# A change to a kernel

A Trainium2 kernel in raw Bass. Each change is traced through the code before it is run; then its result is given, and at the end why.

## The inputs

From the reference program:

~~~python
D_MODEL = 1024
BATCH = 1
SEQ = 128
DEPTH = 2
DEC_BATCH = 1
DEC_SEQ = 512
PAST_LEN = 128
GRID_W = 64
H_A = 4
DK_A = 128
DV_A = 128
CONV_K = 3
CHUNK = 64
H_B = 4
DQK_B = 64
DV_B = 2 * DQK_B
H_C = 8
NOPE_C = 128
ROPE_C = 64
V_C = 128
Q_LORA = 384
KV_LORA = 256
D_FF = 2816
N_EXPERTS = 8
TOP_K = 2
D_FF_EXPERT = 1408
ROPE_BASE = 10000.0
Q_BLOCK = 128
EPS = 1e-6
EVEN_IN_SIZES = (H_A * DK_A, H_A * DK_A, H_A * DV_A, H_A * DV_A, H_A, H_A, H_A, H_A,
                 H_B * 2 * DQK_B, H_B * 2 * DQK_B, H_B * DV_B)
EVEN_IN = sum(EVEN_IN_SIZES)
ODD_IN = Q_LORA + KV_LORA + ROPE_C
kernel_name = 'hybrid_deltanet_diffattn_mla_dit_step'
f32 = jnp.float32
~~~

The reference program's inputs, by name, type and shape:

~~~text
x_prompt: float32 [1, 128, 1024]
x_sample: float32 [1, 512, 1024]
state_delta: float32 [1, 1, 2, 4, 128, 128]
cache_diff_k: float32 [1, 1, 4, 128, 128]
cache_diff_v: float32 [1, 1, 4, 128, 128]
cache_mla_ckv: float32 [1, 1, 128, 256]
cache_mla_krope: float32 [1, 1, 128, 64]
c: float32 [1, 1024]
c_ctx: float32 [1024]
mod_w: float32 [2, 1024, 6144]
mod_b: float32 [2, 6144]
norm_mix: float32 [2, 1024]
norm_ffn: float32 [2, 1024]
final_norm: float32 [1024]
ev_w_in: float32 [1, 1024, 3600]
ev_conv_w: float32 [1, 3, 1536]
ev_a_log: float32 [1, 2, 4]
ev_dt_bias: float32 [1, 2, 4]
ev_onorm: float32 [1, 128]
ev_lambda: float32 [1, 4, 64]
ev_subln: float32 [1, 128]
ev_w_out: float32 [1, 1024, 1024]
ffn_w_gu: float32 [1, 1024, 5632]
ffn_w_down: float32 [1, 2816, 1024]
od_w_in: float32 [1, 1024, 704]
od_q_norm: float32 [1, 384]
od_kv_norm: float32 [1, 256]
od_w_uq: float32 [1, 384, 1536]
od_w_ukv: float32 [1, 256, 2048]
od_w_out: float32 [1, 1024, 1024]
moe_router: float32 [1, 1024, 8]
moe_w_gu: float32 [1, 8, 1024, 2816]
moe_w_down: float32 [1, 8, 1408, 1024]
~~~

## The kernel

This version passes the check below. Parts that the changes do not touch are left out, as marked.

~~~python
from contextlib import ExitStack
import numpy as np
import concourse.bass as bass
from concourse import mybir
ALU = mybir.AluOpType
ACT = mybir.ActivationFunctionType
AX = mybir.AxisListType
F32 = mybir.dt.float32
U32 = mybir.dt.uint32
I32 = mybir.dt.int32
F32R = mybir.dt.float32r
P = 128
D = 1024
KD = D // P
MODS = 2 * 6 * D // 256
MOD_FIRST = 2 * D // 256
# ... lines 17 to 22 left out
H = 4
# ... lines 24 to 28 left out
WS = 5
# ... lines 30 to 32 left out
B32 = 32
NB = NT * H * (P // B32)
# ... lines 35 to 40 stand in the diff
X_BACK = 27
C_ID, C_ONE, C_TRI, C_NEG, C_LVL, C_ROT = 0, 128, 256, 512, 768, 768 + LEVELS * 256
C_IOTA = C_ROT + 128
C_EPS = C_IOTA + IT
# ... lines 45 to 48 left out
S_NORM, S_MODB, S_CONV = 0, 40, 136
# ... lines 50 to 54 left out
    def plan(self, stage, each, turns=1):
# ... lines 56 to 58 left out
    def use(self, stage, j, turn=0):
        before, per, _, _ = self.stages[stage]
        s = j % self.slots
        return s, turn * per[s] + before[s] + j // self.slots
class Steps:
    def __init__(self, eng, sem):
        self.eng, self.sem, self.n, self.off = eng, sem, 0, 0
    def did(self, ins):
        ins.then_inc(self.sem, 1)
        self.n += 1
    def sync(self):
        self.eng.wait_ge(self.sem, self.n + self.off)
    def then(self, ins):
        self.did(ins)
        self.sync()
# ... lines 74 to 78 left out
def spread(ap, axis, n):
    v = ap.unsqueeze(axis)
    shape = list(v.shape)
    shape[axis] = n
    return v.broadcast_to(shape)
# ... lines 84 to 96 left out
def program(nc, I, O):
    with ExitStack() as ctx:
        def sb(name, shape, dt=F32):
            return ctx.enter_context(nc.sbuf_tensor(name, shape, dt))
        def sem(name):
            return ctx.enter_context(nc.semaphore(name))
        with ExitStack() as plain:
            cst = plain.enter_context(nc.sbuf_tensor("cst", [P, CST], F32))
# ... lines 105 to 107 left out
            arena = plain.enter_context(nc.sbuf_tensor("arena", [P, 25600], F32))
# ... lines 109 to 115 left out
        xT = sb("xT", [P, KD * T])
# ... lines 117 to 125 left out
        rstd = sb("rstd", [P, T])
# ... lines 127 to 130 left out
        osd = sb("osd", [P, NT * H])
# ... lines 132 to 134 left out
        rows_dram = nc.dram_tensor("rows", ((ITEMS + 1) * IT, D), F32, kind="Internal").ap()
        tokw = dsm[:, 0, :, :, 0]
        ps = ctx.enter_context(nc.psum_tensor("ps", [P, 4, 1024], F32))
# ... lines 138 to 143 left out
        eps = cst[:, C_EPS:C_EPS + 1]
# ... lines 145 to 151 left out
        xc = xT[:, :].rearrange("p (k t) -> p k t", k=KD)
        tc = tmp[:, :].rearrange("p (k t) -> p k t", k=KD)
        qkvT, zT = chunks(0, 12, T), chunks(7680, 4, T)
# ... lines 155 to 160 stand in the diff
        oS = chunks(5120, NT, 512)
        sE, sM, sC, sDD = (tmp[:, i * 1024:(i + 1) * 1024] for i in range(4))
# ... lines 163 to 166 left out
        dD, dT1 = tmp[:, 2048:3072], tmp[:, 3072:4096]
# ... lines 168 to 174 stand in the diff
        def blocks_of(dram, d, g):
# ... lines 176 to 209 left out
        w_full = [sem(f"w_full{s}") for s in range(WS + 1)]
        ps_full = [sem(f"ps_full{s}") for s in range(4)]
        ps_free = [sem(f"ps_free{s}") for s in range(4)]
        end_full = [sem(f"end_full{s}") for s in range(4)]
        end_free = [sem(f"end_free{s}") for s in range(4)]
        act_step = sem("act_step")
        dve_step = sem("dve_step")
        consts_in, x_in, caches_in, mla_caches_in, state_in = (
# ... lines 218 to 224 stand in the diff
        x_init, eb_ready, diag_ready, xt_ready, pool_step = (
            sem(n) for n in ("x_init", "eb_ready", "diag_ready", "xt_ready", "pool_step"))
        z_out, z_in, x_ready, x_out, xc_in = ([sem(f"{n}{d}") for d in range(2)]
                                              for n in ("z_out", "z_in", "x_ready", "x_out", "xc_in"))
        cm_ready = [sem(f"cm_ready{lv}") for lv in (5, 6)]
# ... lines 230 to 235 stand in the diff
        hhi_ready, oh_ready, items_ready, sel_ready, silu_ready = (
            sem(n) for n in ("hhi_ready", "oh_ready", "items_ready", "sel_ready", "silu_ready"))
        hrow_ready, slot_ready, rows_dma, y_rows_out, rows_back, x_rows_in, xhi_ready, w_used = (
            sem(n) for n in ("hrow_ready", "slot_ready", "rows_dma", "y_rows_out", "rows_back", "x_rows_in", "xhi_ready", "w_used"))
        yg_in = [sem(f"yg_in{t}") for t in range(NT)]
        ya_ready, yc_ready, fsq_ready, out_ready = (
            sem(n) for n in ("ya_ready", "yc_ready", "fsq_ready", "out_ready"))
        dhi_ready, dlo_ready, lead_ready, left_ready, left_pool_ready = (
            sem(n) for n in ("dhi_ready", "dlo_ready", "lead_ready", "left_ready", "left_pool_ready"))
        ex_hi_ready, ex_lo_ready, ehi_ready, elo_ready = (
            sem(n) for n in ("ex_hi_ready", "ex_lo_ready", "ehi_ready", "elo_ready"))
        qkhi_ready, rope_lo_ready, oohi_ready, oolo_ready = (
            sem(n) for n in ("qkhi_ready", "rope_lo_ready", "oohi_ready", "oolo_ready"))
        hlo_ready, fhi_ready, flo_ready = sem("hlo_ready"), sem("fhi_ready"), sem("flo_ready")
        ahi_ready = sem("ahi_ready")
        whi_ready, wlo_ready, wlo_pool_ready = sem("whi_ready"), sem("wlo_ready"), sem("wlo_pool_ready")
        kv_out, state_out, mla_out, y_out = (sem(n) for n in ("kv_out", "state_out", "mla_out", "y_out"))
        astep = Steps(nc.scalar, act_step)
# ... lines 254 to 272 left out
        for b in range(MOD_END, MODS - MOD_FIRST):
            OMOD += [("mB", b)] + [("mA", b + 2)] * (b + 2 < MODS - MOD_FIRST)
        SCAN = [(0, 0), (1, 4), (2, 3), (3, 2), (4, 1)]
# ... lines 276 to 282 stand in the diff
                ("norm2", 1, 1), ("oi", 7, 1), ("mlan", 2, 1), ("uqn", HC, 1), ("uqr", 8, 1), ("kn", HC, 1),
                ("vv", NT + 1, 1), ("att1", len(plan_c), 1), ("oo", 4, 2),
                ("norm3", 1, 1), ("rt", 3, 1), ("ht", NT, 1), ("cnt", 1, 1), ("moe0", 4, 1),
                ("moe", len(ITEM), ITEMS)):
            R.plan(stage, each, turns)
# ... lines 288 to 290 left out
        def slot_use(stage, j, turn=0):
# ... lines 292 to 294 left out
        def filled(last, stage, j, turn=0):
            s, _, written, _ = slot_use(stage, j, turn)
            last.then_inc(written[s], 1)
        def freed(last, stage, j, turn=0):
            s, _, _, free = slot_use(stage, j, turn)
            last.then_inc(free[s], 1)
        def take(stage, j, turn=0):
# ... lines 302 to 305 left out
        def full(eng, stage, j, turn=0):
# ... lines 307 to 309 left out
        def done(eng, stage, j, turn=0):
# ... lines 311 to 337 left out
        def wuse(stage, j, turn=0):
# ... lines 339 to 345 left out
        def block(stage, j, turn=0):
# ... lines 347 to 349 left out
        def load(sync, stage, j, turn=0, expert=0):
            dram, size, each, _, _ = loads[stage]
# ... lines 352 to 367 left out
            else:
                src = dram[bass.ds(turn * each + j, 1), :, 0:size]
            sync.dma_start(wslot[s][:, 0:size], src.rearrange("a p n -> p (a n)")).then_inc(w_full[s], 16)
        def kn_lo(c):
            if c < 6:
                s, _ = wuse("oo", c // 2 % 2, c // 4)
                return wring_x[:, s, c % 2 * TK:(c % 2 + 1) * TK]
            base = (23808, 19968)[c - 6]
# ... lines 376 to 391 stand in the diff
                blocks_in(sync, 0)
# ... lines 393 to 457 left out
        def store_y(sync, half, turn):
            done(sync, "moe", ITEM.index(f"dn{half}"), turn)
            sync.dma_start(
                rows_dram[bass.ds(turn * IT, IT), half * 512:(half + 1) * 512].rearrange("(m p) c -> p m c", p=P),
                yrow[half]).then_inc(y_rows_out, 16)
        def expert_of(sync, item):
            return sync.value_load(item_expert[0:1, bass.ds(item, 1)], min_val=0, max_val=NE - 1)
        def mm(out, lhsT, rhs, first, last):
            return nc.tensor.matmul(out, lhsT, rhs, start=first, stop=last)
        def pe_linear(stage, j, turn, weights, source, n=HT, h_base=None):
# ... lines 468 to 470 left out
            for half in range(2):
                for k in range(nk):
                    if half == 0 and h_base is not None:
                        nc.tensor.wait_ge(h_ready, h_base + k + 1)
# ... lines 475 to 477 left out
        def pe_first(stage, chunks_, h_base):
            weights, slots = [cols(block(stage, c // 2), KD, 256, c % 2) for c in range(chunks_)], []
            for k in range(KD):
                nc.tensor.wait_ge(h_ready, h_base + k + 1)
# ... lines 482 to 493 left out
        def pe_lam():
            nc.tensor.wait_ge(consts_in, 16 * 4)
            nc.tensor.wait_ge(lam_ready, 1)
# ... lines 497 to 507 stand in the diff
            for j in range(2):
# ... lines 509 to 511 left out
        def dve_mod_cols(s, n):
            return nc.vector.tensor_tensor(
                modcol[:, bass.ds(n * 4, 4)].rearrange("p (k c) -> p k c", c=2),
                ps[:, s, 0:4].rearrange("p (k c) -> p k c", c=2),
                spread(wsm[:, bass.ds(n * 2 + S_MODB, 2)], 2, 2), ALU.add)
        def pe_mod():
            nc.tensor.wait_ge(crow_ready, 1)
# ... lines 519 to 532 stand in the diff
                m = (1, 4, 7, 10)[n]
                nc.vector.scalar_tensor_tensor(
                    modA[:, n, :, :], modcol[:, m * 16:m * 16 + 16].rearrange("p (k c) -> p k c", c=2), 1.0,
                    spread(wsm[:, S_NORM + n * 8:S_NORM + n * 8 + 8], 2, 2), ALU.add, ALU.mult
# ... lines 537 to 543 stand in the diff
                    freed(nc.vector.tensor_copy(mrow[:, j * 256:(j + 1) * 256], ps[:, s, 0:256]), "mod", j, i)
                for j in range(2):
                    s = full(dve, "mod", 2 + j, i)
                    freed(dve_mod_cols(s, i * 2 + j), "mod", 2 + j, i)
# ... lines 548 to 553 stand in the diff
            meanwhile()
            s = full(act, f"norm{n}", 0)
            astep.then(nc.scalar.activation(rstd[:, :].rearrange("p (b n) -> p b n", b=2), pair(s), ACT.Ln,
                                            bias=eps, scale=1.0 / D))
            freed(nc.scalar.activation(rstd[:, :], rstd[:, :], ACT.Exp, scale=-0.5), f"norm{n}", 0)
            if n < 4:
                m = (0, 3, 6, 9)[n]
                act.wait_ge(modA_ready, n + 1)
                for k in range(KD):
                    act.wait_ge(hs_ready, 8 * n + k + 1)
                    if n == 1:
                        for a, b, c in SEGS:
                            nc.scalar.activation(fh[0][:, k, a:b], hT[:, k, a:b], ACT.Identity,
                                                 bias=modcol[:, m * 16 + 2 * k + c:m * 16 + 2 * k + c + 1])
                    for a, b, c in SEGS:
                        last = nc.scalar.activation(hT[:, k, a:b], hT[:, k, a:b], ACT.Identity,
                                                    bias=modcol[:, m * 16 + 2 * k + c:m * 16 + 2 * k + c + 1])
# ... lines 571 to 583 stand in the diff
            for k in range(KD):
                for a, b, c in (SEGS if n < 4 else ((0, T, 0),)):
                    A = modA[:, n, k, c:c + 1] if n < 4 else wsm[:, S_NORM + 32 + k:S_NORM + 33 + k]
                    last = nc.vector.scalar_tensor_tensor(hT[:, k, a:b], xc[:, k, a:b], A, rstd[:, a:b],
                                                          ALU.mult, ALU.mult)
                last.then_inc(hs_ready, 1)
# ... lines 590 to 595 left out
        def act_colnorm(act, stage, groups, base, scale, squared=False):
# ... lines 597 to 599 left out
            for four in range(0, len(groups), 4):
                gs = range(four, min(four + 4, len(groups)))
                for g in gs:
                    s = full(act, stage, g)
                    last = nc.scalar.activation(tc[:, first[g], :].rearrange("p (b n) -> p b n", b=2), pair(s), ACT.Ln,
                                                bias=eps, scale=scale[g])
# ... lines 606 to 696 left out
        def act_even_in(act):
            for k in range(KD):
                act.wait_ge(h_ready, k + 1)
# ... lines 700 to 702 left out
            for c in range(12):
# ... lines 704 to 710 left out
                nc.scalar.activation(qkvT[:, c, 0:SEQ], cv[:, 0:SEQ], ACT.Silu)
                nc.scalar.activation(qkvT[:, c, SEQ:T], cv[:, SEQ + 1:T + 1], ACT.Silu).then_inc(qkv_ready, 1)
            for c in range(4):
# ... lines 714 to 719 stand in the diff
            nc.scalar.activation(dsm[:, 2, :, :, :].rearrange("p a t h -> p (a t h)"),
                                 dsm[:, 2, :, :, :].rearrange("p a t h -> p (a t h)"), ACT.Exp, scale=-1.0)
            nc.scalar.activation(wsm[:, S_ALOG:S_ALOG + 8], wsm[:, S_ALOG:S_ALOG + 8], ACT.Exp).then_inc(gate_e, 1)
            act.wait_ge(gate_e, 1)
            nc.scalar.activation(dsm[:, 2, :, :, :].rearrange("p a t h -> p (a t h)"),
                                 dsm[:, 2, :, :, :].rearrange("p a t h -> p (a t h)"), ACT.Ln,
                                 bias=ones[:, 0:1]).then_inc(gate_l, 1)
            act.wait_ge(qkv_ready, 12)
            act_colsquares(l2_groups)
            for c in range(8):
# ... lines 730 to 733 left out
                nc.scalar.activation(qkraw[:, c % 2, :].rearrange("p (b n) -> p b n", b=2), pair(s), ACT.Copy,
                                     scale=64 ** -0.5 if c < H else 1.0).then_inc(ps_free[s], 1)
        def dve_rope(st, raw_in, dst, s, prompt=True):
# ... lines 737 to 739 left out
            nc.vector.tensor_tensor(dst[:, SEQ:T], dst[:, SEQ:T], rtmp, ALU.add).then_inc(ps_free[s], 1)
        def dve_even_in(dve, st):
            dve_elo(dve, 2)
            dve_elo(dve, 3)
            for c in range(12):
# ... lines 745 to 747 left out
                if c:
                    dve.wait_ge(qkv_ready, c)
# ... lines 750 to 775 left out
            nc.vector.reciprocal(beta, beta).then_inc(g_ready, 1)
# ... lines 777 to 814 left out
                        done(nc.tensor, stage, at[("turn", i, 0)])
# ... lines 816 to 938 left out
        def pool_delta(pool):
# ... lines 940 to 953 left out
            nc.gpsimd.tensor_tensor(diag, diag, ident, ALU.add).then_inc(diag_ready, 1)
            for t in range(NT):
                pool.wait_ge(e_out, t + 1)
                for d in range(2):
                    nc.gpsimd.tensor_tensor(quad(DTs[:, t, :])[:, d, :, :], quad(dE[t % 2])[:, d, :, :],
                                            spread(beta[:, d, t, :], 2, P), ALU.mult).then_inc(eb_ready, 1)
# ... lines 960 to 972 left out
            pool.wait_ge(y_rows_out, 16)
            for t in range(NT):
                for n, lv in enumerate((5, 6)):
                    for d in range(2):
# ... lines 977 to 979 left out
                        nc.gpsimd.tensor_tensor(quad(dC[n])[:, d, :, :], quad(DTs[:, t, :])[:, d, :, :],
                                                spread(mask, 1, H), ALU.mult).then_inc(cm_ready[n], 1)
            pool.wait_ge(xt_ready, 2 * NT)
            pool.dma_start(Sst[1], I["state"]).then_inc(state_in, 16)
# ... lines 984 to 1069 left out
            last.then_inc(ps_full[s], 1)
        def pe_mod_a(stage, j, b):
# ... lines 1072 to 1078 stand in the diff
            filled(pe_mod_cols(b % 2, s), stage, jb)
        def act_mod_a(act, stage, j, b):
            s = full(act, stage, j)
            freed(nc.scalar.activation(mrow[:, (b % 2) * 256:(b % 2 + 1) * 256], ps[:, s, 0:256], ACT.Copy), stage, j)
        def act_mod_b(act, stage, j, b):
            s, n = full(act, stage, j), MOD_FIRST + b
            for i in range(2):
                last = nc.scalar.activation(modcol[:, n * 4 + 2 * i:n * 4 + 2 * i + 2], ps[:, s, 2 * i:2 * i + 2], ACT.Identity,
                                            bias=wsm[:, S_MODB + n * 2 + i:S_MODB + n * 2 + i + 1])
            freed(last, stage, j)
        def act_delta(act):
# ... lines 1090 to 1093 left out
            nc.scalar.activation(flat[6], flat[3], ACT.Exp).then_inc(decay_out, 1)
            act.wait_ge(kv_out, 32)
            def decays(t):
                act.wait_ge(e_in, t + 1)
                nc.scalar.activation(dE[t % 2], dE[t % 2], ACT.Exp).then_inc(e_out, 1)
# ... lines 1099 to 1130 left out
        def dve_delta(dve, st):
            s = full(dve, "cum", 0)
            nc.vector.tensor_copy(dsm[:, 2:4, :, :, :].rearrange("p i d t h -> p (i d t h)"), ps[:, s, 0:80]
                                  ).then_inc(ps_free[s], 1)
            done(dve, "cum", 0)
# ... lines 1136 to 1141 stand in the diff
                    last = nc.vector.tensor_tensor(E[:, d, :, :], quad(ps[:, s, :])[:, d, :, :],
                                                   spread(gcum[:, d, t, :], 2, P), ALU.subtract)
# ... lines 1144 to 1194 left out
            nc.vector.memset(Sst[0], 0.0).then_inc(s_zero, 1)
        def widen(dve, t):
            for d in range(2):
                if t in (0, NT - 1):
                    dve.wait_ge(xc_in[d], 16 * 8)
                nc.vector.tensor_tensor(
                    XTs[t % 2][:, d * 512:(d + 1) * 512].rearrange("p (h g c) -> p h g c", h=H, g=4),
                    spread(compact(t, d), 2, 4), spread(diag.rearrange("p (g c) -> p g c", g=4), 1, H), ALU.mult
# ... lines 1203 to 1209 stand in the diff
                S = Sst[min(i, 1)]
# ... lines 1211 to 1244 left out
                last.then_inc(ps_full[s], 1)
# ... lines 1246 to 1252 stand in the diff
                def scaled(out, inp, factor):
                    for d, t in enumerate(tiles):
                        last = nc.vector.tensor_tensor(quad(out)[:, d, :, :], quad(inp)[:, d, :, :],
                                                       spread(factor[:, d, t, :], 2, P), ALU.mult)
# ... lines 1257 to 1283 left out
                for d, t in again:
                    st.then(nc.vector.tensor_tensor(oS[:, t, :], oS[:, t, :], sO[:, d * 512:(d + 1) * 512], ALU.add))
                s = full(dve, "scan", step(i, 4))
                nc.vector.tensor_tensor(S, S, ps[:, s, :], ALU.add).then_inc(ps_free[s], 1)
# ... lines 1288 to 1290 left out
            st.then(nc.vector.tensor_tensor(sq, oF, oF, ALU.mult))
# ... lines 1292 to 1298 stand in the diff
                done(dve, "omod", OMOD.index(what))
# ... lines 1300 to 1306 left out
        def act_onorm(act):
# ... lines 1308 to 1314 stand in the diff
                if what == "mA":
# ... lines 1316 to 1324 left out
        def pe_out(stage):
            for turn in range(2):
                for j in range(4):
# ... lines 1328 to 1337 stand in the diff
            for a, b, at, grp in ((0, SEQ, 0, 0), (SEQ, HT, SEQ, 1), (HT, T, 512, 1)):
                xs = xT[:, bass.ds(c * T + a, b - a)]
                last = nc.vector.scalar_tensor_tensor(xs, ps[:, s, at:at + b - a],
                                                      modcol[:, bass.ds(c * 2 + (gate * 16 + grp), 1)], xs,
                                                      ALU.mult, ALU.add)
# ... lines 1343 to 1460 left out
        def pool_hlo(pool):
            for k in range(KD):
                pool.wait_ge(h_ready, 8 + k + 1)
# ... lines 1464 to 1523 left out
        def act_odd_qkv(act):
            scale = 192 ** -0.5
# ... lines 1526 to 1530 left out
            for c in range(4):
# ... lines 1532 to 1534 left out
                nc.scalar.activation(qraw[:, c % 2, :].rearrange("p (b n) -> p b n", b=2), pair(s), ACT.Copy,
                                     scale=scale).then_inc(ps_free[s], 1)
# ... lines 1537 to 1595 left out
        def pe_router():
            w, slots = block("rt", 0), [take("rt", i) for i in range(3)]
            for k in range(KD):
                nc.tensor.wait_ge(h_ready, 24 + k + 1)
# ... lines 1600 to 1618 left out
        def dve_router(dve, st):
# ... lines 1620 to 1639 left out
            nc.vector.tensor_tensor(oh, oh1, oh2, ALU.add).then_inc(oh_ready, 1)
# ... lines 1641 to 1672 left out
            nc.vector.tensor_copy(item_expert[0:1, ITEMS + 2:2 * ITEMS + 3], bigf[0:1, :]).then_inc(items_ready, 1)
# ... lines 1674 to 1803 left out
        def act_moe(act):
# ... lines 1805 to 1810 left out
                act_whi(act, b, 0)
# ... lines 1812 to 1817 stand in the diff
                    for j in range(EC):
# ... lines 1819 to 1823 left out
                        nc.scalar.activation(sgE[:, j % 2, :, :], pair(s, P), ACT.Silu).then_inc(silu_ready, 1)
# ... lines 1825 to 1838 left out
        def act_xhi(act, q, i):
            s = full(act, "moe", ITEM.index(f"xt{q}"), i)
            nc.scalar.activation(xg[:, q, 0, :], ps[:, s, 0:2 * IT], ACT.Copy).then_inc(xhi_ready, 1)
# ... lines 1842 to 1846 left out
        def act_ahi(act, j, i):
            s = full(act, "moe", ITEM.index(f"tr{j}"), i)
            nc.scalar.activation(ahi[:, j, :], ps[:, s, 0:IT], ACT.Copy).then_inc(ahi_ready, 1)
# ... lines 1850 to 1854 left out
        def pool_rows(pool):
# ... lines 1856 to 1861 left out
            pool.wait_ge(y_rows_out, 16)
# ... lines 1863 to 1867 left out
        def pool_moe(pool):
# ... lines 1869 to 1873 left out
            pool.wait_ge(y_rows_out, n * 32 + 16)
            nc.gpsimd.tensor_tensor(att[:, 12:13], eps, eps, ALU.subtract).then_inc(rows_back, 1)
# ... lines 1876 to 1881 left out
        def dve_y(dve, half, i):
            s = full(dve, "moe", ITEM.index(f"dn{half}"), i)
            dve.wait_ge(rows_dma, 16 * 2 * NT)
            dve.wait_ge(y_rows_out, i * 32 + 16)
# ... lines 1886 to 1950 left out
        def dve_fin(dve):
            at = FIN.index
            def add(t):
                dve.wait_ge(ya_ready, t + 1)
                nc.vector.scalar_tensor_tensor(yg[:, 2 * t, :], yg[:, 2 * t + 1, :], tokw[:, 1, t:t + 1],
                                               yg[:, 2 * t, :], ALU.mult, ALU.add).then_inc(yc_ready, 1)
# ... lines 1957 to 1988 left out
        def _(sync):
            sync.dma_start(wsm[:, :], I["wsm"]).then_inc(consts_in, 16)
# ... lines 1991 to 2008 stand in the diff
            pool.dma_start(O["dk"], kT[:, :, 0:SEQ]).then_inc(kv_out, 16)
# ... lines 2010 to 2013 left out
            pool.dma_start(O["state"], Sst[0]).then_inc(state_out, 16)
# ... lines 2015 to 2017 left out
            pool.dma_start(ckv[:, :, T:TK], I["cckv"]).then_inc(mla_caches_in, 16)
            pool.dma_start(krT[:, T:TK], I["ckr"]).then_inc(mla_caches_in, 16)
# ... lines 2020 to 2029 left out
        def _(act):
            act.wait_ge(consts_in, 16 * 4)
            nc.scalar.activation(csilu[:, :], wsm[:, S_C:S_C + 16], ACT.Silu).then_inc(csilu_ready, 1)
            for i in range(2):
                s = full(act, "lam", i)
                nc.scalar.activation(lam_e[:, i:i + 1], ps[:, s, 0:1], ACT.Exp).then_inc(ps_free[s], 1)
            act_norm(act, 0, lambda a, k: a.wait_ge(x_in, 16))
# ... lines 2037 to 2056 left out
            act_late_oo(act)
            act_norm(act, 3, lambda a, k: done(a, "oo", k % 4, k // 4))
# ... lines 2059 to 2064 stand in the diff
            st = Steps(dve, dve_step)
            dve.wait_ge(consts_in, 16 * 4)
# ... lines 2067 to 2076 left out
            st.then(nc.vector.tensor_scalar(neglam[:, :], neglam[:, :], -LAM_INIT, None, ALU.add))
# ... lines 2078 to 2081 left out
            dve_even_in(dve, st)
# ... lines 2083 to 2093 stand in the diff
            for j in range(FC):
# ... lines 2095 to 2097 left out
            dve_fdn(dve)
            dve_norm(dve, st, 2)
# ... lines 2100 to 2106 stand in the diff
            dve_fin(dve)
# ... lines 2108 to 2115 stand in the diff
            pe_colnorm("obn", obn_groups, 8)
            pe_delta()
# ... lines 2118 to 2138 left out
def kernel(**inputs):
# ... lines 2140 to 2154 left out
    before = (i[:, None] <= i[None, :]).astype(_np.float64)
# ... lines 2156 to 2220 left out
    I = {n[3:]: nc.dram_tensor(n, a.shape, F32, kind="ExternalInput").ap() for n, a in arrays.items()}
# ... lines 2222 to 2233 left out
~~~

## The check

Each version is built for the chip and then run in the instruction-level simulator with its race detector on. The run must end, and the outputs must be finite and agree with the reference within bounds. A version can fail by a data race, a semaphore race, a deadlock, NaN or inf, wrong values, a read of memory that it has not written, or a refusal by the build. The simulator fills memory that was never written with NaN and refuses most reads of bytes that still belong to an earlier tile. The race detector takes semaphore waits and drains, with what follows from them, as order. Queue order serves between TensorE's matmuls and transposes, except in the row-tile case below; on another engine it does not order a compute instruction's write after an earlier compute instruction's read, whatever the distance. It also counts as data races, when nothing orders them, two engines on one PSUM bank and 32-partition quadrant, reads included; two matmuls from different row tiles of one tiling mode into one bank and quadrant; and two Pool instructions in which different Q7 cores both read or both write the same 16 partitions, the cores being counted from each operand's start partition. A wait on an engine's compute instruction covers its earlier compute instructions. Most reads of SBUF or PSUM bytes last written under another tensor's name are refused, padding included.

## Change 1, to the kernel above

~~~diff
--- before.py
+++ after.py
@@ -35,6 +35,7 @@
 NEG = -30000.0
 EPS = 1e-6
 LAM_INIT = 0.8 - 0.6
+LOG_EXP = "natural_log_exp_and_others"
 IT = 2 * P
 ITEMS = (2 * T + NE * (IT - 1)) // IT
 LK = 11
@@ -155,6 +156,7 @@
         qT, kT, vB = chunks(10240, H, T), chunks(12800, H, TK), chunks(15872, NT + 1, 512)
         pB, aB = chunks(18944, 4, T), chunks(21504, 2, T)
         qkraw, raw, cv = chunks(22784, 2, T), arena[:, 24064:24064 + 643], arena[:, 24708:24708 + 641]
+        zeros = arena[:, 24064:25088]
         rtmp = rstd[:, 0:DEC_SEQ]
         tok = chunks(10240, NT, 1024)
         DTs, Ais = chunks(15360, NT, 1024), chunks(20480, NT, 1024)
@@ -168,7 +170,7 @@
         diag = cst[:, C_LVL:C_LVL + P]
         Sst = [hT[:, :, :].rearrange("p k t -> p (k t)")[:, i * 1024:(i + 1) * 1024] for i in range(2)]
         dC, gb = [tmp[:, 4096:5120], Sst[0]], Sst[1]
-        crow = rstd[:, 0:KD * 32]
+        crow, crow0 = rstd[:, 0:KD * 32], arena[:, 0:KD * 32]
         def compact(t, d):
             ap = Sst[1][:, d * 512 + t * P:d * 512 + (t + 1) * P] if t < 4 else rstd[:, 256 + d * P:256 + (d + 1) * P]
             return ap.rearrange("p (h c) -> p h c", h=H)
@@ -218,7 +220,7 @@
             sem(n) for n in ("consts_in", "x_in", "caches_in", "mla_caches_in", "state_in"))
         csilu_ready, crow_ready, lam_ready, modA_ready = (
             sem(n) for n in ("csilu_ready", "crow_ready", "lam_ready", "modA_ready"))
-        sq_ready, hs_ready, h_ready = (sem(n) for n in ("sq_ready", "hs_ready", "h_ready"))
+        sq_ready, sq_sum, hs_ready, h_ready = (sem(n) for n in ("sq_ready", "sq_sum", "hs_ready", "h_ready"))
         conv_ready, qkv_ready, cn_sq, cn_out = (sem(n) for n in ("conv_ready", "qkv_ready", "cn_sq", "cn_out"))
         gate_in, gate_e, gate_l, g_ready = (sem(n) for n in ("gate_in", "gate_e", "gate_l", "g_ready"))
         decay_in, decay_out = sem("decay_in"), sem("decay_out")
@@ -230,6 +232,7 @@
         mx_ready, a_ready = sem("mx_ready"), sem("a_ready")
         gb_ready, e_in, e_out, c_ready, dt_ready = (
             sem(n) for n in ("gb_ready", "e_in", "e_out", "c_ready", "dt_ready"))
+        rows_zero = sem("rows_zero")
         s_zero, r_ready, vd_ready = sem("s_zero"), sem("r_ready"), sem("vd_ready")
         os_ready, od_ready, on_ready = sem("os_ready"), sem("od_ready"), sem("on_ready")
         top_ready, top_exp = sem("top_ready"), sem("top_exp")
@@ -276,7 +279,7 @@
         ITEM = (["gu0", "gu1"] + [x for j in range(2, EC) for x in (f"gu{j}", f"tr{j - 2}")]
                 + [f"tr{EC - 2}", "dn0", f"tr{EC - 1}"] + [f"xt{q}" for q in range(4)] + ["dn1"])
         for stage, each, turns in (
-                ("lam", 2, 1), ("mod", 4, MOD_FIRST // 2), ("norm0", 1, 1), ("qkv", 12, 1), ("z", 4, 1), ("gat", 1, 1),
+                ("lam", 2, 1), ("norm0", 1, 1), ("mod", 4, MOD_FIRST // 2), ("qkv", 12, 1), ("z", 4, 1), ("gat", 1, 1),
                 ("qk", 16, 1), ("l2", 8, 1), ("vb", NT, 1), ("att0", len(plan_b), 1), ("obn", H, 1),
                 ("cum", 1, 1), ("tri", len(TRI), 1), ("scan", len(STEP), 1), ("omod", len(OMOD), 1), ("onrm", NT, 1), ("eo", 4, 2),
                 ("norm1", 1, 1), ("fgu", 2 * FC, 1), ("fdn", 2, 4),
@@ -376,16 +379,16 @@
             return arena_x[:, base:base + TK]
         def load_stage(sync, stage):
             each, turns = loads[stage][2:4]
+            if stage == "mod2":
+                sync.wait_ge(rows_zero, 1)
+                sync.dma_start(rows_dram[IT:(ITEMS + 1) * IT, :].rearrange("(m p) c -> p m c", p=P),
+                               spread(zeros, 1, 2 * ITEMS)).then_inc(y_rows_out, 16)
             for turn in range(turns):
                 for j in range(each):
                     load(sync, stage, j, turn)
                     if stage == "mod2":
                         carry(sync, j)
         def carry(sync, j):
-            if j == WS - 1:
-                sync.wait_ge(s_zero, 1)
-                sync.dma_start(rows_dram[IT:(ITEMS + 1) * IT, :].rearrange("(m p) c -> p m c", p=P),
-                               spread(Sst[0], 1, 2 * ITEMS)).then_inc(y_rows_out, 16)
             if WS - 1 <= j < MOD_TRI + WS - 1 and (j - WS + 1) % 2 == 0:
                 blocks_out(sync, (j - WS + 1) // 2, 0)
             if j == MOD_TRI + WS - 1:
@@ -497,11 +500,11 @@
             for i in range(2):
                 s = take("lam", i)
                 mm(ps[:, s, 0:1], cst[0:64, C_ONE:C_ONE + P], lam_pr[:, i:i + 1], True, True).then_inc(ps_full[s], 1)
-        def pe_mod_rows(w, s):
+        def pe_mod_rows(w, s, c):
             for r in range(2):
                 for g in range(4):
                     k = 4 * r + g
-                    last = mm(ps[32 * g:32 * g + 32, s, 0:256], crow[:, k * 32:(k + 1) * 32],
+                    last = mm(ps[32 * g:32 * g + 32, s, 0:256], c[:, k * 32:(k + 1) * 32],
                               w[:, k * 256:(k + 1) * 256], r == 0, r == 1)
             return last
         def pe_mod_cols(buf, s):
@@ -519,14 +522,14 @@
             for i in range(MOD_FIRST // 2):
                 for j in range(2):
                     w, s = block("mod", j, i), take("mod", j, i)
-                    filled(pe_mod_rows(w, s), "mod", j, i)
+                    filled(pe_mod_rows(w, s, crow0), "mod", j, i)
                 for j in range(2):
                     done(nc.tensor, "mod", j, i)
                     s = take("mod", 2 + j, i)
                     filled(pe_mod_cols(j, s), "mod", 2 + j, i)
-        def dve_crow(dve, st):
-            st.then(nc.vector.memset(crow, 0.0))
-            nc.vector.tensor_copy(crow.rearrange("p (k c) -> p k c", c=32)[:, :, 0:2],
+        def dve_crow(dve, st, c):
+            st.then(nc.vector.memset(c, 0.0))
+            nc.vector.tensor_copy(c.rearrange("p (k c) -> p k c", c=32)[:, :, 0:2],
                                   csilu[:, :].rearrange("p (k c) -> p k c", c=2)).then_inc(crow_ready, 1)
         def dve_modA(norms):
             for n in norms:
@@ -537,7 +540,9 @@
                     ).then_inc(modA_ready, 1)
         def dve_mod(dve, st):
             dve.wait_ge(csilu_ready, 1)
-            dve_crow(dve, st)
+            dve_crow(dve, st, crow0)
+            for k in range(1, SQ):
+                dve_sq_sum(dve, 0, k)
             for i in range(MOD_FIRST // 2):
                 for j in range(2):
                     s = full(dve, "mod", j, i)
@@ -548,6 +553,7 @@
             done(dve, "mod", 3, MOD_FIRST // 2 - 1)
             dve_modA([0])
         def act_norm(act, n, x_done, meanwhile=lambda: None):
+            act.preload_act_table_set(LOG_EXP)
             for k in range(KD):
                 x_done(act, k)
                 nc.scalar.activation(tc[:, k, :], xc[:, k, :], ACT.Square).then_inc(sq_ready, 1)
@@ -571,13 +577,25 @@
                     last.then_inc(h_ready, 1)
         def pe_norm(n):
             s = take(f"norm{n}", 0)
-            for k in range(KD):
-                nc.tensor.wait_ge(sq_ready, 8 * n + k + 1)
+            summed = (0, sq_sum, (SQ - 1) * (n + 1))
+            single = [(k, sq_ready, 8 * n + k + 1) for k in range(SQ, KD)]
+            parts = single + [summed] if n in (0, 2) else [summed] + single
+            for i, (k, sem_, count) in enumerate(parts):
+                nc.tensor.wait_ge(sem_, count)
                 for half in range(2):
                     last = nc.tensor.matmul(pair(s)[:, half, :], ones, tc[:, k, half * HT:(half + 1) * HT],
-                                            start=(k == 0), stop=(k == KD - 1))
+                                            start=(i == 0), stop=(i == len(parts) - 1))
             filled(last, f"norm{n}", 0)
+        SQ = KD - 2
+        def dve_sq_sum(dve, n, k):
+            dve.wait_ge(sq_ready, 8 * n + k + 1)
+            if n or k > 1:
+                dve.wait_ge(sq_sum, n * (SQ - 1) + k - 1)
+            nc.vector.tensor_tensor(tc[:, 0, :], tc[:, 0, :], tc[:, k, :], ALU.add).then_inc(sq_sum, 1)
         def dve_norm(dve, st, n):
+            if n == 2:
+                for k in range(1, SQ):
+                    dve_sq_sum(dve, n, k)
             done(dve, f"norm{n}", 0)
             if n < 4:
                 dve.wait_ge(modA_ready, n + 1)
@@ -714,6 +732,7 @@
                 s = full(act, "z", c)
                 nc.scalar.activation(zT[:, c, :].rearrange("p (b n) -> p b n", b=2), pair(s), ACT.Silu
                                      ).then_inc(ps_free[s], 1)
+            act.preload_act_table_set(LOG_EXP)
             act.wait_ge(gate_in, 1)
             gr = gates_sb[:, :].rearrange("p (t c) -> p t c", c=16)
             nc.scalar.activation(gr[:, :, 8:16], gr[:, :, 8:16], ACT.Exp, scale=-1.0)
@@ -1072,7 +1091,7 @@
             if b == 0:
                 nc.tensor.wait_ge(crow_ready, 2)
             w, s = block("mod2", b), take(stage, j)
-            filled(pe_mod_rows(w, s), stage, j)
+            filled(pe_mod_rows(w, s, crow), stage, j)
         def pe_mod_b(stage, ja, jb, b):
             done(nc.tensor, stage, ja)
             s = take(stage, jb)
@@ -1136,6 +1155,7 @@
             nc.vector.tensor_tensor(ed, glast, gcum, ALU.subtract).then_inc(decay_in, 1)
             dve.wait_ge(kv_out, 32)
             dve.wait_ge(cn_out, 8 + H)
+            dve.wait_ge(y_rows_out, 16)
             def exponents(t):
                 s, E = full(dve, "tri", prod("grow", t)), quad(dE[t % 2])
                 for d in range(2):
@@ -1203,7 +1223,7 @@
                     ).then_inc(xt_ready, 1)
         sR, sV, sD, sO = sE, sM, sC, sDD
         def pe_scan():
-            nc.tensor.wait_ge(s_zero, 2)
+            nc.tensor.wait_ge(s_zero, 1)
             for d in range(2):
                 done(nc.tensor, "tri", prod("XT", NT - 1, 6, d))
             for i, tiles in enumerate(SCAN):
@@ -1246,7 +1266,7 @@
         def dve_scan(dve, st):
             dve.wait_ge(decay_out, 1)
             done(dve, "tri", prod("XT", NT - 1, 6, 1))
-            dve.wait_ge(s_zero, 2)
+            dve.wait_ge(s_zero, 1)
             seen = set()
             for i, tiles in enumerate(SCAN):
                 S = Sst[min(i, 1)]
@@ -1292,7 +1312,6 @@
             nc.vector.tensor_reduce(osd[:, :], sq.rearrange("p (i c) -> p i c", c=P), AX.X, ALU.add
                                     ).then_inc(os_ready, 1)
             dve.wait_ge(od_ready, 1)
-            st.then(nc.vector.reciprocal(osd[:, :], osd[:, :]))
             nc.vector.tensor_tensor(oF.rearrange("p (i c) -> p i c", c=P), oF.rearrange("p (i c) -> p i c", c=P),
                                     spread(osd[:, :], 2, P), ALU.mult).then_inc(on_ready, 1)
             for what in OMOD[-2:]:
@@ -1308,7 +1327,8 @@
             for i, (what, b) in enumerate(OMOD):
                 if i == 4:
                     act.wait_ge(os_ready, 1)
-                    nc.scalar.activation(osd[:, :], osd[:, :], ACT.Sqrt, bias=eps, scale=1.0 / P).then_inc(od_ready, 1)
+                    astep.then(nc.scalar.activation(osd[:, :], osd[:, :], ACT.Ln, bias=eps, scale=1.0 / P))
+                    nc.scalar.activation(osd[:, :], osd[:, :], ACT.Exp, scale=-0.5).then_inc(od_ready, 1)
                 (act_mod_a if what == "mA" else act_mod_b)(act, "omod", i, b)
         def pe_onorm():
             for i, (what, b) in enumerate(OMOD):
@@ -1328,10 +1348,12 @@
                     if j % 2 == 0:
                         w = block(stage, j // 2, turn)
                     pe_linear(stage, j, turn, cols(w, KD, 256, j % 2), from_h)
-        def dve_residual(dve, stage, each, turns, gate):
+        def dve_residual(dve, stage, each, turns, gate, norm):
             for turn in range(turns):
                 for j in range(each):
                     dve_residual_chunk(dve, stage, each, turn, j, gate)
+                    if 2 <= turn * each + j <= SQ:
+                        dve_sq_sum(dve, norm, turn * each + j - 1)
         def dve_residual_chunk(dve, stage, each, turn, j, gate):
             s = full(dve, stage, j, turn)
             c = turn * each + j
@@ -1812,6 +1834,7 @@
             for q in range(4):
                 act_gathered(act, "moe0", q, q, 0)
             act.wait_ge(hrow_ready, NT)
+            act.preload_act_table(ACT.Silu)
             n = items_of(act)
             with act.Fori(0, ITEMS) as i:
                 with act.If(i < n):
@@ -1991,18 +2014,19 @@
             sync.dma_start(cst[:, 0:C_COLS], I["cst"]).then_inc(consts_in, 16)
             sync.dma_start(lam_in[:, :], I["lam"]).then_inc(consts_in, 16)
             sync.dma_start(cossin[:, :, :], I["cossin"]).then_inc(consts_in, 16)
+            sync.dma_start(xT[:, :], I["x"]).then_inc(x_in, 16)
             for stage in loads:
                 if stage == "moe":
                     load_items(sync)
                 else:
                     load_stage(sync, stage)
-                if stage == "mod":
-                    sync.dma_start(xT[:, :], I["x"]).then_inc(x_in, 16)
             sync_fin(sync)
         @block_.gpsimd
         def _(pool):
             pool_ex_lo(pool)
             full(pool, "z", 3)
+            pool.wait_ge(qkv_ready, 12)
+            nc.gpsimd.memset(zeros, 0.0).then_inc(rows_zero, 1)
             pool.dma_start(kT[:, :, T:TK], I["ck"]).then_inc(caches_in, 16)
             pool.dma_start(vB[:, NT, :], I["cv"]).then_inc(caches_in, 16)
             done(pool, "qk", 15)
@@ -2059,6 +2083,7 @@
             act.wait_ge(top_ready, 1)
             nc.scalar.activation(tw, tw, ACT.Exp).then_inc(top_exp, 1)
             act_moe(act)
+            act.preload_act_table_set(LOG_EXP)
             act_fin(act)
         @block_.vector
         def _(dve):
@@ -2083,11 +2108,10 @@
             dve.wait_ge(caches_in, 32)
             att0[1](dve, st)
             dve_colnorm(dve, st, "obn", obn_groups)
-            nc.vector.memset(Sst[0], 0.0).then_inc(s_zero, 1)
-            dve_crow(dve, st)
+            dve_crow(dve, st, crow)
             dve_delta(dve, st)
             dve_scan(dve, st)
-            dve_residual(dve, "eo", 4, 2, 2)
+            dve_residual(dve, "eo", 4, 2, 2, 1)
             for j in range(2):
                 dve_flo(dve, j)
             dve_norm(dve, st, 1)
@@ -2100,7 +2124,7 @@
             dve_odd(dve, st)
             att1[1](dve, st)
             dve_late_oo(dve)
-            dve_residual(dve, "oo", 4, 2, 8)
+            dve_residual(dve, "oo", 4, 2, 8, 3)
             dve_norm(dve, st, 3)
             dve_router(dve, st)
             dve_moe(dve)
@@ -2108,8 +2132,8 @@
         @block_.tensor
         def _(pe):
             pe_lam()
+            pe_norm(0)
             pe_mod()
-            pe_norm(0)
             pe_even_in()
             pe.wait_ge(caches_in, 32)
             att0[0]()
~~~

### Trace

1. The hunks, in order.
- `LOG_EXP` names an activation table set.
- `zeros = arena[:, 24064:25088]` is a new view. `crow0 = arena[:, 0:256]` joins `crow` in `rstd`.
- Semaphores `sq_sum` and `rows_zero` are added.
- The plan puts "norm0" before "mod".
- The zero fill of `rows_dram` moves from `carry` at j = WS-1 to the head of "mod2", with source `zeros` instead of `Sst[0]`.
- `pe_mod_rows` and `dve_crow` take the buffer as an argument.
- `dve_mod` runs five sums. `pe_norm` multiplies one summed chunk and two single ones. `dve_sq_sum` is new, called also from `dve_norm(2)` and `dve_residual`.
- Table preloads are added on ScalarE.
- `dve_delta` waits `y_rows_out` 16. The scan's `s_zero` waits become 1.
- `osd`: Sqrt and reciprocal become Ln and Exp.
- The x load comes earlier. Pool memsets `zeros`. The first `Sst[0]` memset goes. PE runs `pe_norm(0)` before `pe_mod`.

2. Counts of `sq_sum`. `SQ = KD - 2` is 6, so k runs 1..5 and each norm adds 5: totals 5, 10, 15, 20 for n = 0..3. PE waits `(SQ - 1) * (n + 1)`, which gives those totals. In `dve_residual`, `2 <= c <= SQ` gives c = 2..6, k = 1..5. DVE's own wait `n * (SQ - 1) + k - 1` is 5 at n=1,k=1, 9 at n=1,k=5 and 19 at n=3,k=5, always the count just reached. At n=0,k=1 there is no wait, and nothing of DVE's is pending on `tc[:, 0, :]`. Consecutive VectorE read-after-writes need a semaphore by the Trainium skill's VectorE page, and this wait supplies it. `sq_ready` 8n+k+1 covers both chunk 0 and chunk k. `SQ` is assigned in `program` before any of these functions is called.

3. Arithmetic in `pe_norm`. Chunk 0 holds the squares of 0..5; the singles are 6 and 7. Three products per half, `start` at i == 0, `stop` at i == 2. For n = 0 and 2 the summed part is last, for 1 and 3 first. Each half of `pair(s)` is its own bank, so the two starts do not clear each other. Eight chunks are counted once each.

4. Can the sums deadlock? At n=0 ACT issues all eight squares after `x_in`, whose load is now ahead of every weight load. DVE sums with no need of PE; PE norm0 waits `sq_sum` 5, then goes on to mod. ACT frees norm0 after Exp and only then waits `modA_ready`, which DVE raises after mod. PE mod slot 0 needs that norm0 free, already given. No cycle. At n=3, DVE finishes chunk 2, frees its slot, and waits for the square of chunk 1; ACT's `x_done` is `done(act, "oo", 1, 0)`, met by DVE's earlier free. The last sum, at c=6, needs square 5; chunk 7 follows, then squares 6 and 7. At n=2 the sums come after `dve_fdn`, and PE takes singles first. ACT's `x_done` for n=1,2 and `act_late_oo` are left out.

5. Ring order. In `use`, the count is `turn * per[s] + before[s] + j // self.slots`. With norm0 ahead of mod, slot 0 sees lam, norm0, mod; PE issues exactly `pe_lam`, `pe_norm(0)`, `pe_mod`. ACT releases norm0 before DVE can release mod on slot 0, because PE takes the slot in between. DVE's late `done(dve, "norm0", 0)` then finds a count already passed. Every increment is ordered.

6. Is `rstd` written while `crow` is read? ACT's Ln for norm0 writes `rstd` before PE does mod rows; that would collide with the old `crow`, but mod now reads `crow0` in `arena`, memset and copied by DVE before `crow_ready` 1. `qkvT` also begins at arena 0: its first write is ACT's Silu on c=0, after `h_ready`, which needs `modA_ready`, which DVE raises after `done(dve, "mod", 3, ...)`. PE's row reads are complete by then. The second `crow`, in `rstd`, is filled as formerly and PE waits `crow_ready` 2.

7. `zeros` covers 24064..25087: `raw` 24064..24706 and `cv` 24708..25348 in part; `qkraw` ends at 22784+1280 = 24064, so it is clear. Pool waits `qkv_ready` 12, the last Silu from `cv`. DVE's last conv instruction precedes that Silu, as `conv_ready` suggests, though the lines of the conv are left out. The SP queue waits `rows_zero` before its DMA, so the bytes are written under the name `arena`. The source [P, 2*ITEMS, 1024] has the old shape.

8. Who overwrites `zeros` next? `Ais` spans 20480..25599, so t=3 and t=4 overlap. DVE waits `y_rows_out` 16 before `exponents`; ACT's `decays` need `e_in`, and Pool needs `e_out`, so the delta writers descend from that wait. Whether attention uses 24064 and above is in unprinted lines; the printed `pB` and `aB` end at 22784. The wait itself cannot block: Pool needs only qkv and z, and stages before "mod2" feed PE up to there. The loads table is not printed.

9. Removal of the first `Sst[0]` memset. Its waits were the SP fill and the count 2. The surviving memset in the DVE delta code increments `s_zero` once, and both scan waits ask for 1. Before that, `dC[1]`, which is `Sst[0]`, is fully written by Pool before PE reads it. Is Pool's write ordered after the old reads of `hT`? Pool waits `e_out`, from ACT after DVE's `e_in`, and DVE by then has passed attention and `cn_out`, later on PE than the even-in products. It is ordered. No other printed line waits on `s_zero`.

10. `osd`: Ln(x/128 + eps), then Exp with -0.5, equals 1/sqrt. `astep.then` waits between the two, `od_ready` comes from Exp, and DVE multiplies by `osd` directly. The reciprocal's removal matches.

11. The preloads choose Ln/Exp or Silu. The Trainium skill says one shipped set holds both exp and ln, with cheap functions as filler, and that a load is normally placed before any activation that needs one, so values do not rest on the preload. The builder's method is not printed.

12. Weighing: no fault follows from the printed lines. The riskiest new access is the DMA read of `zeros` against `Ais`, closed by `dve.wait_ge(y_rows_out, 16)`; next, `crow0` against `qkvT`, closed by the mod waits. The remaining doubt is unprinted use of the arena. The forecast is a pass.

Verdict before the run: it passes the check (chance of passing: 77 in 100).

### Result

The version passed the check. It also gave the right result on a Trainium2 chip.

## Why change 1 passed

A near version failed with a data race:

~~~text
RaceCondition: Single-core race (core 0)
WRITE(rstd) without proper synchronization with prior op WRITE(rstd) which is DVE instruction #9, but this WRITE is only synchronized with DVE instructions through #2.
Prior Instruction I-2652 : DVE Memset wait:S[csilu_ready]>=1 out=[dt.float32@rstd_set:[[640, 128], [1, 256]]] mode=Const constant=0  update:S[dve_step]++1
Current Instruction I-1114 : ACT Activation wait:S[ps_full0]>=2 out=[dt.float32@rstd_set:[[640, 128], [1, 640]]] in=[dt.float32@ps_set:[[4096, 128], [512, 2], [1, 320]], dt.float32@cst_set+2944:[[2952, 128], [1, 1]], 0.0009765625, 0] func=ActivationFunctionType.Ln  update:S[act_step]++1
~~~

From that version to this one (the hunks that bear on the fault; 19 others are left out):

~~~diff
--- before.py
+++ after.py
@@ -169,5 +171,5 @@
         Sst = [hT[:, :, :].rearrange("p k t -> p (k t)")[:, i * 1024:(i + 1) * 1024] for i in range(2)]
         dC, gb = [tmp[:, 4096:5120], Sst[0]], Sst[1]
-        crow = rstd[:, 0:KD * 32]
+        crow, crow0 = rstd[:, 0:KD * 32], arena[:, 0:KD * 32]
         def compact(t, d):
             ap = Sst[1][:, d * 512 + t * P:d * 512 + (t + 1) * P] if t < 4 else rstd[:, 256 + d * P:256 + (d + 1) * P]
@@ -498,9 +501,9 @@
                 s = take("lam", i)
                 mm(ps[:, s, 0:1], cst[0:64, C_ONE:C_ONE + P], lam_pr[:, i:i + 1], True, True).then_inc(ps_full[s], 1)
-        def pe_mod_rows(w, s):
+        def pe_mod_rows(w, s, c):
             for r in range(2):
                 for g in range(4):
                     k = 4 * r + g
-                    last = mm(ps[32 * g:32 * g + 32, s, 0:256], crow[:, k * 32:(k + 1) * 32],
+                    last = mm(ps[32 * g:32 * g + 32, s, 0:256], c[:, k * 32:(k + 1) * 32],
                               w[:, k * 256:(k + 1) * 256], r == 0, r == 1)
             return last
@@ -520,12 +523,12 @@
                 for j in range(2):
                     w, s = block("mod", j, i), take("mod", j, i)
-                    filled(pe_mod_rows(w, s), "mod", j, i)
+                    filled(pe_mod_rows(w, s, crow0), "mod", j, i)
                 for j in range(2):
                     done(nc.tensor, "mod", j, i)
                     s = take("mod", 2 + j, i)
                     filled(pe_mod_cols(j, s), "mod", 2 + j, i)
-        def dve_crow(dve, st):
-            st.then(nc.vector.memset(crow, 0.0))
-            nc.vector.tensor_copy(crow.rearrange("p (k c) -> p k c", c=32)[:, :, 0:2],
+        def dve_crow(dve, st, c):
+            st.then(nc.vector.memset(c, 0.0))
+            nc.vector.tensor_copy(c.rearrange("p (k c) -> p k c", c=32)[:, :, 0:2],
                                   csilu[:, :].rearrange("p (k c) -> p k c", c=2)).then_inc(crow_ready, 1)
         def dve_modA(norms):
@@ -538,5 +541,7 @@
         def dve_mod(dve, st):
             dve.wait_ge(csilu_ready, 1)
-            dve_crow(dve, st)
+            dve_crow(dve, st, crow0)
+            for k in range(1, SQ):
+                dve_sq_sum(dve, 0, k)
             for i in range(MOD_FIRST // 2):
                 for j in range(2):
@@ -572,11 +578,23 @@
         def pe_norm(n):
             s = take(f"norm{n}", 0)
-            for k in range(KD):
-                nc.tensor.wait_ge(sq_ready, 8 * n + k + 1)
+            summed = (0, sq_sum, (SQ - 1) * (n + 1))
+            single = [(k, sq_ready, 8 * n + k + 1) for k in range(SQ, KD)]
+            parts = single + [summed] if n in (0, 2) else [summed] + single
+            for i, (k, sem_, count) in enumerate(parts):
+                nc.tensor.wait_ge(sem_, count)
                 for half in range(2):
                     last = nc.tensor.matmul(pair(s)[:, half, :], ones, tc[:, k, half * HT:(half + 1) * HT],
-                                            start=(k == 0), stop=(k == KD - 1))
+                                            start=(i == 0), stop=(i == len(parts) - 1))
             filled(last, f"norm{n}", 0)
+        SQ = KD - 2
+        def dve_sq_sum(dve, n, k):
+            dve.wait_ge(sq_ready, 8 * n + k + 1)
+            if n or k > 1:
+                dve.wait_ge(sq_sum, n * (SQ - 1) + k - 1)
+            nc.vector.tensor_tensor(tc[:, 0, :], tc[:, 0, :], tc[:, k, :], ALU.add).then_inc(sq_sum, 1)
         def dve_norm(dve, st, n):
+            if n == 2:
+                for k in range(1, SQ):
+                    dve_sq_sum(dve, n, k)
             done(dve, f"norm{n}", 0)
             if n < 4:
@@ -1073,5 +1092,5 @@
                 nc.tensor.wait_ge(crow_ready, 2)
             w, s = block("mod2", b), take(stage, j)
-            filled(pe_mod_rows(w, s), stage, j)
+            filled(pe_mod_rows(w, s, crow), stage, j)
         def pe_mod_b(stage, ja, jb, b):
             done(nc.tensor, stage, ja)
~~~

With norm0 ahead of mod, ScalarE's Ln writes all of `rstd` early, while the mod stage still needs its `crow` buffer. The line that keeps this right is `crow, crow0 = rstd[:, 0:KD * 32], arena[:, 0:KD * 32]`. `dve_mod` fills `crow0`, and `pe_mod` multiplies from it, so the first rows are outside `rstd`. `crow0` shares arena 0 with `qkvT`, whose printed Silu writes follow `h_ready`, hence `modA_ready`, hence the end of mod.

The near version kept the buffer in `rstd`. Its message names the pair: DVE Memset I-2652, columns 0 to 255, and ACT Ln I-1114, columns 0 to 639. The Ln waits `ps_full0` >= 2, and norm0's products there waited, besides their slot, only for `sq_ready`, so nothing tied it to DVE #9. The memset waits only `csilu_ready`. The detector's rule, from the check, is that only semaphore waits and drains, with what follows from them, order such writes.

In this version `sq_sum` also puts the sums, and so the earlier memset, before norm0's last products, since the summed part comes last for n = 0, and so before the Ln. That alone would not protect PE's later mod reads from Ln; moving the buffer does (not run separately). The second fill, `dve_crow(dve, st, crow)`, stays in `rstd` after attention.

The trace in hindsight. Step 6 decided it: it saw Ln on `rstd` against the old `crow` and closed it with `crow0` and the mod waits. It stressed PE's reads; the message names the memset, the same overlap.

Step 4 has one false order: "chunk 7 follows, then squares 6 and 7". Square 6 waits `done(a, "oo", k % 4, k // 4)`, that is `oo` 2 of turn 1, chunk 6, so it need not follow chunk 7. Nothing rests on it.

Steps 7, 8 and 9 leaned on left-out lines: the conv's last DVE access, attention's use of the arena, and PE's reads of `dC`. The pass settles these for the simulated run. It also settles the preloads of step 11, which the build accepted.

To carry over. When a stage is moved earlier, check each scratch view that shares a tensor with its outputs, and follow the waits from the scratch's writes and its readers to the first write of that output.
